# A change to a kernel

A Trainium2 kernel in Tile. Each change is traced through the code before it is run; then its result is given, and at the end why.

## The inputs

From the reference program:

~~~python
D_MODEL = 1024
BATCH = 1
SEQ = 512
DEPTH = 2
GRID_W = 64
CTX_LEN = 256
HEAD_DIM = 64
MIX_WIDTH = D_MODEL
A_HEADS = MIX_WIDTH // (2 * HEAD_DIM)
A_WIDTH = A_HEADS * HEAD_DIM
DECAY_LORA = 64
ICLR_LORA = 64
GATE_LORA = 128
B_HEADS = MIX_WIDTH // (2 * HEAD_DIM)
B_KV_HEADS = 2
WINDOW = 128
BLOCK = 128
C_HEADS = MIX_WIDTH // (2 * HEAD_DIM)
NA_KH = 8
NA_KW = 16
NA_QC = 16
NA_KC = 32
D_HEADS = MIX_WIDTH // (2 * HEAD_DIM)
D_KV_HEADS = 2
D_FF = 4 * D_MODEL
ROPE_BASE = 10000.0
NORM_EPS = 1e-6
GN_EPS = 64e-5
NEG_INF = -1e30
ATTN_SCALE = HEAD_DIM ** -0.5
N_EVEN = (DEPTH + 1) // 2
N_ODD = DEPTH // 2
A_IN = 3 * A_WIDTH + 2 * DECAY_LORA + 2 * ICLR_LORA + GATE_LORA
B_IN = (B_HEADS + 2 * B_KV_HEADS) * HEAD_DIM
C_IN = 3 * C_HEADS * HEAD_DIM
D_IN = (D_HEADS + 2 * D_KV_HEADS) * HEAD_DIM
EVEN_IN = A_IN + B_IN
ODD_IN = C_IN + D_IN
kernel_name = "hybrid_rwkv7_window_natten_gqa_diffusion_trunk"
~~~

The reference program's inputs, by name, type and shape:

~~~text
x: float32 [1, 512, 1024]
c: float32 [1, 1024]
ctx: float32 [1, 256, 1024]
c_ctx: float32 [1024]
w_ada: float32 [2, 1024, 6144]
b_ada: float32 [2, 6144]
g_pre_mix: float32 [2, 1024]
g_post_mix: float32 [2, 1024]
g_pre_ff: float32 [2, 1024]
g_post_ff: float32 [2, 1024]
w_in_even: float32 [1, 1024, 2688]
w_in_odd: float32 [1, 1024, 2304]
w_out: float32 [2, 1024, 1024]
w_ff1: float32 [2, 1024, 4096]
w_ff2: float32 [2, 4096, 1024]
a_mu_prev: float32 [1, 1920]
a_mu_next: float32 [1, 1920]
a_w0: float32 [1, 2, 512]
a_w2: float32 [1, 2, 64, 512]
a_a0: float32 [1, 2, 512]
a_a2: float32 [1, 2, 64, 512]
a_g2: float32 [1, 128, 512]
a_k_k: float32 [1, 512]
a_k_a: float32 [1, 512]
a_r_k: float32 [1, 8, 64]
a_gn_w: float32 [1, 512]
a_gn_b: float32 [1, 512]
b_sink: float32 [1, 8]
c_rpb: float32 [1, 8, 15, 31]
d_q_gain: float32 [1, 64]
d_k_gain: float32 [1, 64]
~~~

## The kernel

This version passes the check below. Parts that the changes do not touch are left out, as marked.

~~~python
import math
from contextlib import ExitStack, contextmanager
import numpy as np
import concourse.bass as bass
import concourse.tile as tile
from concourse import bass_utils, mybir
from concourse._compat import with_exitstack
F32 = mybir.dt.float32
F32R = mybir.dt.float32r
AF = mybir.ActivationFunctionType
ALU = mybir.AluOpType
AX = mybir.AxisListType
PSUM = bass.MemoryType.PSUM
DRAM = bass.MemoryType.DRAM
D = 1024
KT = 8
L = 512
CTX = 256
T = L + CTX
# ... lines 20 to 26 stand in the diff
NP = 8
NCH = 12
FWD = [8, 9, 10, 11] + list(range(8))
BWD = [11, 10, 9, 8] + list(range(7, -1, -1))
VEC = {}
_n = 0
for _name, _w in [("c", 8), ("cc", 8), ("bada0", 48), ("bada1", 48), ("gpm", 16), ("gqm", 16), ("gpf", 16), ("gqf", 16),
# ... lines 34 to 45 left out
def constants():
# ... lines 47 to 49 left out
    blk = (p[:, None] // 64 == p[None, :] // 64).astype(np.float32)
# ... lines 51 to 56 left out
    up = p[:, None] >= 64
# ... lines 58 to 60 left out
    tok = np.arange(L)
# ... lines 62 to 72 left out
    nm = np.zeros((128, 3, 256), np.float32)
    for i, m in enumerate((0, 1, 3)):
        qc = 16 * m + p % 16
        ws = np.clip(qc - 8, 0, 48)[:, None]
# ... lines 77 to 83 left out
ROT = np.concatenate([np.arange(16), 32 + np.arange(16), 16 + np.arange(16), 48 + np.arange(16)])
E_ROT = [1920 + 128 * j for j in range(4)] + [2432]
O_ROT = [2048] + [1536 + 128 * j for j in range(4)]
def layout(i):
# ... lines 88 to 96 left out
    def put(name, a):
        vec[:, VEC[name]] = a
# ... lines 99 to 109 left out
    put("ka", fm(f["a_k_a"][0]))
    put("rk", fm(f["a_r_k"][0]))
    put("gnw", fm(f["a_gn_w"][0]))
    put("gnb", fm(f["a_gn_b"][0]))
    put("qg", np.tile(f["d_q_gain"][0][ROT], 2)[:, None])
    put("kg", np.tile(f["d_k_gain"][0][ROT], 2)[:, None])
# ... lines 116 to 121 stand in the diff
        "cT": np.ascontiguousarray(f["ctx"][0].T.reshape(KT, 128, CTX).transpose(1, 0, 2)),
        "vec": vec,
        "wada": np.ascontiguousarray(f["w_ada"].reshape(2, 4, 2, 128, 12, 512).transpose(0, 4, 1, 3, 2, 5)),
        "we": mt(f["w_in_even"][0], E_COL, E_ROT),
        "wo_in": mt(f["w_in_odd"][0], O_COL, O_ROT),
        "wout": np.stack([mt(f["w_out"][l], range(0, 1024, 128)) for l in range(2)]),
        "wf1": np.stack([mt(f["w_ff1"][l], range(0, 4096, 128)) for l in range(2)]),
        "wf2": np.ascontiguousarray(f["w_ff2"].reshape(2, NFF, 128, D)),
# ... lines 130 to 136 stand in the diff
        "rot": rot,
    }
NAMES = ["xT", "cT", "vec", "wada", "we", "wo_in", "wout", "wf1", "wf2", "lw2", "la2", "lg2", "rpb", "con", "scan", "nm", "rot"]
# ... lines 140 to 142 left out
def trunk(ctx: ExitStack, tc: tile.TileContext, xT, cT, vec_d, wada, we, wo_in, wout, wf1, wf2, lw2_d, la2_d, lg2_d,
          rpb_d, con_d, scan_d, nm_d, rot_d, out, dbg=None):
    nc = tc.nc
    V, S, G, PE = nc.vector, nc.scalar, nc.gpsimd, nc.tensor
    tt, ts, stt = V.tensor_tensor, V.tensor_scalar, V.scalar_tensor_tensor
    def act(o, i, f=AF.Copy, **k):
        return S.activation(o, i, f, **k)
    def pool(name, bufs=1, **k):
        return tc.tile_pool(name=name, bufs=bufs, reuse_waits="tile", **k)
# ... lines 152 to 157 stand in the diff
    nc.sync.dma_start(vec, vec_d)
    C = {k: con[:, s] for k, s in CON.items()}
    VV = {k: vec[:, s] for k, s in VEC.items()}
    ident = C["ident"]
    def dump(name, ap, off=0):
        if dbg is not None and name in dbg:
# ... lines 164 to 173 left out
    def one():
        return PS[0].tile([128, 512], F32, name="x1")
    def wide():
        return PS[1].tile([128, 1024], F32, name="b2")
    def aux():
# ... lines 179 to 181 left out
        tt(o_lo, x, o_hi.bitcast(F32), op=ALU.subtract)
    class Stream:
        def __init__(self, wp, srcs, raws, n, cols=None):
            self.wp, self.srcs, self.raws, self.n = wp, srcs, raws, n
            self.raw, self.got, self.taken = [], [], 0
        def load(self):
            while len(self.raw) < len(self.srcs) and len(self.raw) < len(self.got) + self.raws:
                t = self.wp.tile([128, KT, 128], F32, name="w_raw", bufs=self.raws)
                src = self.srcs[len(self.raw)]
                nc.sync.dma_start(t if len(src.shape) == 3 else t.rearrange("p a b -> p (a b)"), src)
                self.raw.append(t)
        def ahead(self, n):
            while len(self.got) < min(len(self.srcs), self.taken + n):
                self.load()
                hi = self.wp.tile([128, KT, 128], F32R, name="w_hi", bufs=self.n)
                lo = self.wp.tile([128, KT, 128], F32R, name="w_lo", bufs=self.n)
                split(hi, lo, self.raw[len(self.got)])
                self.raw[len(self.got)] = None
                self.got.append((hi, lo))
            self.load()
        def take(self):
            self.ahead(1)
            self.taken += 1
            return self.got[self.taken - 1]
    def chain(o, pairs):
        for n, (a, b) in enumerate(pairs):
            PE.matmul(o, a, b, start=n == 0, stop=n == len(pairs) - 1)
    def three(ah, al, bh, bl, n):
        return [x for k in range(n) for x in ((ah(k), bh(k)), (ah(k), bl(k)), (al(k), bh(k)))]
# ... lines 211 to 213 left out
        nt = n // 128
# ... lines 215 to 217 left out
        ms = sp.tile([128, 8], F32, name="ms")
        ts(ms[:, :nt], pc[:, :nt], 1.0 / D, 1e-6, op0=ALU.mult, op1=ALU.add)
        rs = sp.tile([128, 8], F32, name="rs")
# ... lines 221 to 228 left out
    def square_sum(pl, h, sq, nb=1):
        act(sq, h, AF.Square)
        acc = pl.tile([128, 256], F32, name="nacc", bufs=nb)
# ... lines 232 to 242 left out
    def residual(pl, l, sub, c, o, acc, h, store, nxt=None):
        n = h.shape[2]
        res = []
        yield from rstd_bcast(acc, n, res)
        for m in range(KT):
            stt(o[:, m], o[:, m], go[:, l, sub, c, m:m + 1], res[0][:, :n], op0=ALU.mult, op1=ALU.mult)
            if m % 4 == 3:
                tt(h[:, m - 3:m + 1], h[:, m - 3:m + 1], o[:, m - 3:m + 1], op=ALU.add)
                yield
        store()
        if nxt:
            l, sub, uh, ul, tok = nxt
            acc = square_sum(pl, h, o)
            yield
            yield
            yield from rstd_bcast(acc, n, res)
            yield from modulated(pl, h, res[1], n, l, sub, c, uh, ul, tok)
    si = cp.tile([128, KT, 2], F32, name="si")
    th = cp.tile([128, 16], F32, name="th")
    cc = vec[:, 0:16]
    act(th, cc, AF.Tanh, scale=0.5)
    ts(th, th, 0.5, 0.5, op0=ALU.mult, op1=ALU.add)
# ... lines 265 to 271 left out
                w = wa.tile([128, 2, 512], F32, name="w_raw")
                eng.dma_start(w, todo.pop(0))
                got.append(w)
        for _ in range(n - 1):
# ... lines 276 to 309 left out
    def utiles(pl, w=T):
        return ([pl.tile([128, w], F32R, name=f"uh{k}") for k in range(KT)],
                [pl.tile([128, w], F32R, name=f"ul{k}") for k in range(KT)])
    scr = dp.tile([21, 128, T], F32, name="scr")
    hsc = dp.tile([128, KT, T], F32, name="hsc")
    mixd = dp.tile([KT, 128, T], F32, name="mixd")
# ... lines 316 to 318 left out
    om = cp.tile([128, 15], F32, name="om")
    tt(om, VV["mup"], VV["mun"], op=ALU.add)
    ts(om, om, -1.0, 1.0, op0=ALU.mult, op1=ALU.add)
    def heads_rstd(pl, x, n, ops, out, name="t0", bufs=2, **k):
        nt = n // 128
        sq = pl.tile([128, T], F32, name=name, bufs=bufs)
# ... lines 325 to 343 left out
    def product(w, uh, ul, a, b, step=8):
        hi, lo = w
        ps = one()
        pairs = three(lambda k: hi[:, k, :], lambda k: lo[:, k, :], lambda k: uh[k][:, a:b], lambda k: ul[k][:, a:b], KT)
        for j, (x, y) in enumerate(pairs):
            PE.matmul(ps[:, 0:b - a], x, y, start=j == 0, stop=j == len(pairs) - 1)
            if j % step == step - 1 and j < len(pairs) - 1:
                yield
        return ps
    def columns(W, ms, uh, ul, done, parts=lambda m: ((0, L), (L, T))):
        for m in ms:
            w = W.take()
            for n, (a, b) in enumerate(parts(m)):
                ps = yield from product(w, uh, ul, a, b)
                if n == 0:
                    W.ahead(1)
                done(m, a, b, ps)
                yield
# ... lines 362 to 369 left out
    def rope(pl, x, rot, n=L):
# ... lines 371 to 376 left out
    def qstack(dst, x, h, n0, n1):
# ... lines 378 to 380 left out
        tt(dst[b, n0:n1], x[a, n0:n1], dst[a, n0:n1].bitcast(F32), op=ALU.subtract)
    def kstack(kh, kl, x, h, n0, n1):
        a = slice(h * 64, h * 64 + 64)
        b = slice(64 - h * 64, 128 - h * 64)
        act(kh[a, n0:n1], x[a, n0:n1])
# ... lines 386 to 453 stand in the diff
                    vals = None
                    yield
# ... lines 456 to 462 stand in the diff
                yield
            elif it == "flush":
                while soft or vals:
                    yield from advance(None)
# ... lines 467 to 471 left out
    def units(us, n):
        items = None
        g = us[0]
        while True:
            try:
                next(g)
                yield None
            except StopIteration as e:
                items = e.value
                break
        for u in range(len(us)):
            g, nxt = (us[u + 1] if u + 1 < len(us) else None), None
            for it in items:
                yield it
                for _ in range(n):
                    if g is not None:
                        try:
                            next(g)
                        except StopIteration as e:
                            g, nxt = None, e.value
            while g is not None:
                try:
                    next(g)
                    yield None
                except StopIteration as e:
                    g, nxt = None, e.value
            items = nxt
    def units_b(bt):
        env = {}
        def unit(jp):
            if jp == 0:
# ... lines 503 to 505 left out
                vf = bt.tile([128, T], F32, name="qf", bufs=2)
                nc.sync.dma_start(vf, scr[20])
                yield
                yield from rope(bt, kf, env["rot"])
                ks = env["ks"] = []
                for g in range(2):
                    kh = bt.tile([128, T], F32R, name=f"kh{g}")
                    kl = bt.tile([128, T], F32R, name=f"kl{g}")
# ... lines 514 to 522 stand in the diff
            qf = bt.tile([128, T], F32, name="qf", bufs=2)
            nc.sync.dma_start(qf, scr[15 + jp])
            yield
            yield from rope(bt, qf, env["rot"])
            yield
            items = []
            def stacks():
# ... lines 530 to 534 left out
                return qs, bt.tile([128, T], F32, name="om")
            held = []
            for blk in range(6):
                q0 = blk * 128
                lo, hi = (max(0, blk - 1), min(3, blk + 1)) if blk < 4 else (0, -1)
                nl = hi - lo + 1
                kbs = list(range(lo, hi + 1)) + [4, 5]
                st = 512 - nl * 128
                def score(h, ps, q0=q0, lo=lo, hi=hi, blk=blk, nl=nl, st=st):
                    if not held:
                        held.append(stacks())
                    q = held[0][0][h][:, q0:q0 + 128]
                    if nl:
                        scores(ps, st, q, kh[:, lo * 128:(hi + 1) * 128], kl[:, lo * 128:(hi + 1) * 128])
                        if blk > 0:
                            tt(ps[:, st:st + 128], ps[:, st:st + 128], C["tri"][:, 0:128], op=ALU.add)
                        if blk < 3:
# ... lines 552 to 567 stand in the diff
                env["rot"] = rot_table(dt)
                kf = dt.tile([128, T], F32, name="kf", bufs=2)
                nc.sync.dma_start(kf, scr[0])
                vf = dt.tile([128, T], F32, name="kf", bufs=2)
                nc.sync.dma_start(vf, scr[1])
# ... lines 573 to 575 left out
                yield from rope(dt, kf, env["rot"])
                yield
                ks = env["ks"] = []
                for g in range(2):
                    kh = dt.tile([128, T], F32R, name="kh", bufs=2)
                    kl = dt.tile([128, T], F32R, name="kl", bufs=2)
# ... lines 582 to 590 stand in the diff
            qf = dt.tile([128, L], F32, name="qf", bufs=2)
            nc.sync.dma_start(qf, scr[2 + jp][:, :L])
            yield
            yield from head_norm(dt, qf, VV["qg"], L)
            yield
            yield from rope(dt, qf, env["rot"])
            ts(qf, qf, 0.125, None, op0=ALU.mult)
            yield
            qs = []
            for h in range(2):
                q = dt.tile([128, L], F32R, name="qs", bufs=4)
# ... lines 602 to 608 stand in the diff
                def score(h, ps, q0=q0):
# ... lines 610 to 633 stand in the diff
            ks, qs = [], []
            for h in range(2):
                a = slice(h * 64, h * 64 + 64)
                b = slice(64 - h * 64, 128 - h * 64)
                q = ct.tile([128, L], F32R, name="qs", bufs=4)
# ... lines 639 to 641 left out
                tt(qv[b], qfv[a], qv[a].bitcast(F32), op=ALU.subtract)
                kh = ct.tile([128, T], F32R, name="kh", bufs=4)
                kl = ct.tile([128, T], F32R, name="kl", bufs=4)
                kstack(kh, kl, kf, h, 0, T)
# ... lines 646 to 671 stand in the diff
                def score(h, ps, m=m, s0=s0):
                    kh, kl = ks[h]
                    kh3 = kh[:, :L].rearrange("p (r c) -> p r c", c=64)
                    kl3 = kl[:, :L].rearrange("p (r c) -> p r c", c=64)
                    q = qs[h][:, m * 128:(m + 1) * 128]
# ... lines 677 to 697 stand in the diff
        lw2 = rc.tile([128, 512], F32, name="lw2")
        la2 = rc.tile([128, 512], F32, name="la2")
# ... lines 700 to 729 left out
        ts(gl, gl, 0.5, 0.5, op0=ALU.mult, op1=ALU.add)
        return lg2, gl
    def prep(p, R, rt, iv, sts, vks, res, wait):
# ... lines 733 to 746 left out
        for d in range(2):
# ... lines 748 to 775 left out
            if d == 0:
                yield FRONT
                st, vk = sts[p % 2], vks[p % 2]
                XI = st.tile([128, NCH, 2, 64], F32, name="XI")
# ... lines 780 to 786 left out
                BK = [st.tile([128, NCH, 128], F32, name=f"bk{d}") for d in range(2)]
# ... lines 788 to 829 left out
            pr = iv.tile([128, 256], F32, name="pr")
# ... lines 831 to 846 left out
        for _ in wait():
            n += 1
            yield QUIET
        for _ in range(n, NP):
# ... lines 851 to 868 left out
    def mix_state(sc):
        SS = [sc.tile([128, 2, 128], F32, name=f"S{i}") for i in range(2)]
        ZZ = [sc.tile([128, 2, 2, 2, 64], F32, name=f"Z{i}") for i in range(2)]
# ... lines 872 to 875 left out
    def chunks(p, y, ct, pch, bufs, res):
        SS, ZZ, BD = bufs
        AR, BK, XI, v, vr, wc, kds = res[p]
        nxt = {}
# ... lines 880 to 891 left out
            Gs = ct.tile([128, 2, 2, 128], F32, name="Gs", bufs=4)
            tt(Gs, pg, C["mg"].rearrange("p (d t) -> p d t", d=2).unsqueeze(2).to_broadcast([128, 2, 2, 128]), op=ALU.mult)
            nxt["G", i] = Gs
        def pre_t(ii):
# ... lines 896 to 899 left out
            bt = ct.tile([128, 2, 2, 128], F32, name="bt", bufs=2)
            act(bt, pt)
            nxt["t", ii] = bt
        def pre_v(ii):
            Zt = ZZ[ii % 2]
            pv = one()[:, 0:256].rearrange("p (s f) -> p s f", s=2)
# ... lines 906 to 922 left out
        St = None
        chb = None
        for i in range(NCH):
            ii, s = divmod(i, 2)
            Gs, bt = nxt["G", i], nxt["t", ii]
            cd = (FWD[i], BWD[i])
            Zt = ZZ[ii % 2][:, s]
            cha = pch.tile([128, 512], F32, name="cha", bufs=2)
            chb = pch.tile([128, 512], F32, name="chb")
            pr, py, pu, pd = cha[:, 0:128], cha[:, 128:256], chb[:, 0:128], chb[:, 128:384]
            if i:
                for d in range(2):
                    PE.matmul(pr[d * 64:d * 64 + 64, 0:128], AR[d][:, cd[d], 0:64], St[:, d, :], start=True, stop=False)
            for h in range(2):
                for d in range(2):
                    PE.matmul(pr[d * 64:d * 64 + 64, h * 64:h * 64 + 64], Gs[:, d, h, 0:64], Zt[:, d, h, :], start=not i, stop=not i or h == 1)
            rr = ct.tile([128, 128], F32, name="rr")
            act(rr, pr)
            if i + 2 < NCH:
                pre_g(i + 2)
                if s == 1 and ii + 2 < 6:
# ... lines 944 to 990 left out
        sq = ct.tile([128, T], F32, name="t", bufs=2)
# ... lines 992 to 1005 left out
        tt(yv, yv, r12.unsqueeze(2).to_broadcast([128, 12, 64]), op=ALU.mult)
        yield
        pt = wide()
# ... lines 1009 to 1018 left out
    def drain(*gs, fill=lambda: None):
        gs = list(gs)
# ... lines 1021 to 1037 left out
    with psum(4, 1), pool("pat", 2, space=PSUM) as pat, pool("wp", side="right") as wp, pool("ub", 1, side="right") as ub:
        uh, ul = utiles(ub)
        ms = [19, 20, 15, 16, 17, 18] + list(range(15))
        W = Stream(wp, [we[m] for m in ms], 2, 2)
        PS[2] = pat
        with pool("ini", 1, side="right") as ip, pool("wa", 8, side="right") as wa0:
# ... lines 1044 to 1049 left out
            drain(ada(wa0, 8, one, [(0, q) for q in range(4)], nc.sync))
# ... lines 1051 to 1058 left out
        R = mix_setup(mixs[1].enter_context(pool("rc")))
        btx = ExitStack()
        with pool("po", 1, side="right") as pp:
# ... lines 1062 to 1065 left out
                    cur[m] = pp.tile([128, T], F32, name="po", bufs=2)
# ... lines 1067 to 1081 left out
            while next(cg, "end") != "end":
                n += 1
                due += RATE1 if ab else RATE2
                while due >= 1:
# ... lines 1086 to 1090 left out
                    if ab is None and n > 6 * 12 + 3:
                        if first is None:
                            mix_lora(R)
                            first = prep(0, R, rt, iv, sts, vks, res, lambda: waits[0]())
# ... lines 1095 to 1101 left out
            if first is None:
                mix_lora(R)
                first = prep(0, R, rt, iv, sts, vks, res, lambda: waits[0]())
    p3w = {"x": ctx.enter_context(ExitStack())}
    with ExitStack() as p2:
# ... lines 1107 to 1109 left out
        bufs = mix_state(mx)
# ... lines 1111 to 1125 left out
        for p in range(4):
            cg, ahead, n = go_, [], 0
            def behind():
# ... lines 1129 to 1132 left out
                if p < 3:
                    waits[0] = last
# ... lines 1135 to 1173 left out
        for _ in mix_out(3, ys[1], gate, tl, res):
            next(ag, None)
        m = 0
        for _ in ag:
# ... lines 1178 to 1190 left out
    GROUPS = [(0, slice(0, 256)), (0, slice(256, 512)), (1, slice(512, 768))]
    pend = []
    def tick():
        if pend and next(pend[0], pend) is pend:
            pend.pop(0)
# ... lines 1196 to 1202 stand in the diff
        uh, ul = utiles(ub, w)
        def matmuls(o, pairs):
            step = 12 if o.shape[-1] <= 256 else 6
            for n, (a, b) in enumerate(pairs):
# ... lines 1207 to 1212 stand in the diff
            def mixed(gi):
# ... lines 1214 to 1221 stand in the diff
            nm = mixed(0)
            for gi, (c, tok) in enumerate(groups):
                mh, ml = nm
                h = op.tile([128, KT, 256], F32, name="h", bufs=2)
                nc.sync.dma_start(h, hin(c, tok))
                o = op.tile([128, KT, 256], F32, name="o", bufs=2)
                acc = op.tile([128, 256], F32, name="acc", bufs=2)
                for m in range(KT):
# ... lines 1230 to 1239 left out
                    else:
                        sq = op.tile([128, 256], F32, name="sq")
# ... lines 1242 to 1247 left out
                    if m == 3 and gi + 1 < len(groups):
                        nm = mixed(gi + 1)
                def store(h=h, tok=tok):
                    nc.scalar.dma_start(hsc[:, :, tok], h)
# ... lines 1252 to 1254 left out
            def up(fs, j, tok):
                a, b = tok.start, tok.stop
                hi, lo = f1[j]
                ps = one()
                matmuls(ps[:, 0:b - a], three(lambda k: hi[:, k, :], lambda k: lo[:, k, :],
                                              lambda k: uh[k][:, tok], lambda k: ul[k][:, tok], KT))
                fh, fl = fs[j]
                rl = fsp.tile([128, 512], F32, name="rl", bufs=2)
                r = rl[:, 0:b - a]
                act(r, ps[:, 0:b - a], AF.Relu)
                act(fh[:, tok], r, AF.Square)
                tt(r, r, r, op=ALU.mult)
                tt(fl[:, tok], r, fh[:, tok].bitcast(F32), op=ALU.subtract)
# ... lines 1268 to 1273 stand in the diff
            W.ahead(1)
            for tok in ([GROUPS[0][1], GROUPS[1][1]] if l else parts):
                while len(pend) > (tok.stop < w):
# ... lines 1277 to 1329 stand in the diff
        p3.enter_context(psum(6, 0, 2))
        ubx = ctx.enter_context(ExitStack())
        ub = ubx.enter_context(pool("ub1", 1, side="right"))
        u1 = []
        def into(tok):
            if not u1:
                u1.extend(utiles(ub, T))
            return (1, 0, u1[0], u1[1], tok)
        g = out_ff(0, W, ub, into)
        next(g)
        if dbg and "h0" in dbg:
            for _ in g:
                pass
            nc.sync.dma_start(dbg["h0"], hsc.rearrange("p k t -> k p t"))
# ... lines 1344 to 1387 stand in the diff
                    c["k"] = at.tile([128, T], F32, name="ck", bufs=2)
                act(c["k"][:, a:b], ps[:, :n])
            elif m < 14:
                if a == 0:
                    c["w"] = at.tile([128, 4, 8, 32], F32, name="vw", bufs=2)
                    pr_ = ps.rearrange("p (r c) -> p r c", c=64)
                    for i in range(4):
                        s0 = min(max(16 * i - 8, 0), 32)
                        if i % 2:
                            V.tensor_copy(c["w"][:, i], pr_[:, :, s0:s0 + 32])
                        else:
                            act(c["w"][:, i], pr_[:, :, s0:s0 + 32])
                else:
                    c["c"] = at.tile([128, CTX], F32, name="vc", bufs=2)
                    act(c["c"], ps[:, :n])
# ... lines 1403 to 1410 stand in the diff
            nonlocal W5
            if cgs and 4 - len(cgs) < begun + 2 and next(cgs[0], "end") == "end":
                cgs.pop(0)
                if not cgs:
                    colx.close()
                    ubx.close()
                    wp5 = p5.enter_context(pool("wp5", side="right"))
                    W5 = ffstream(wp5, 1)
        for _ in range(6):
            step()
        def need(pr):
            while "q" not in cols.get(pr, ()):
                step()
            return [cols[pr][x] for x in "kqwc"]
        def started(pr):
# ... lines 1426 to 1436 stand in the diff
            n += 1
            if n % 2 == 0:
                step()
            if W5 and n % 4 == 0:
                W5.ahead(min(8, len(W5.got) + 1))
        while W5 is None:
            step()
# ... lines 1444 to 1454 stand in the diff
    arrs = layout(inputs)
    nc = bacc.Bacc("TRN2", target_bir_lowering=False, num_devices=1)
    arrays, args = {}, []
    for name in NAMES:
        a = np.ascontiguousarray(arrs[name])
        arrays[f"in_{name}_dram"] = a
        args.append(nc.dram_tensor(f"in_{name}_dram", a.shape, mybir.dt.from_np(a.dtype), kind="ExternalInput").ap())
# ... lines 1462 to 1467 left out
~~~

## The check

Each version is built for the chip and then run in the instruction-level simulator with its race detector on. The run must end, and the outputs must be finite and agree with the reference within bounds. A version can fail by a data race, a semaphore race, a deadlock, NaN or inf, wrong values, a read of memory that it has not written, or a refusal by the build. The simulator fills memory that was never written with NaN and refuses most reads of bytes that still belong to an earlier tile. Tile gives a tile its slot at its first write; tiles of one tag take their slots in the order in which the code first writes them, while other ready work may be reordered; a deadlock over slots is found when the kernel is built.

## Change 1, to the kernel above

~~~diff
--- before.py
+++ after.py
@@ -20,7 +20,7 @@
 NFF = 32
 NEG = -1.0e30
 EM05 = math.exp(-0.5)
-RATE1, RATE2, RATE3, RATE4 = 2.0, 1.5, 1.9, 1.2
+RATE1, RATE2, RATE3, RATE4 = 2.0, 1.5, 1.8, 1.2
 QUIET = "quiet"
 FRONT = "front"
 QS = 21
@@ -116,6 +116,7 @@
     put("sink", np.broadcast_to(f["b_sink"][0][None], (128, 8)))
     rpb = np.zeros((8, 15, 63), f["c_rpb"].dtype)
     rpb[:, :, 16:47] = f["c_rpb"][0][:, ::-1, ::-1]
+    rpb = np.stack([np.stack([rpb[:, :, c + 8 * m:c + 8 * m + 32] for c in range(16)], 1) for m in range(3)], 1)
     con, scan, nm, rot = constants()
     return {
         "xT": np.ascontiguousarray(f["x"][0].T.reshape(KT, 128, L).transpose(1, 0, 2)),
@@ -130,7 +131,7 @@
         "lw2": np.ascontiguousarray(f["a_w2"][0].reshape(128, 512)),
         "la2": np.ascontiguousarray(f["a_a2"][0].reshape(128, 512)),
         "lg2": np.ascontiguousarray(f["a_g2"][0].reshape(128, 512)),
-        "rpb": rpb,
+        "rpb": np.ascontiguousarray(rpb),
         "con": con,
         "scan": scan,
         "nm": nm,
@@ -152,6 +153,7 @@
     cp = ctx.enter_context(pool("cp"))
     sp = ctx.enter_context(pool("sp", 4))
     dp = ctx.enter_context(pool("dp", space=DRAM))
+    ctx.enter_context(tc.manual_schedule(engines={mybir.EngineType.DVE}))
     con = cp.tile([128, NCON], F32, name="con")
     nc.sync.dma_start(con, con_d)
     vec = cp.tile([128, NVEC], F32, name="vec")
@@ -386,68 +388,61 @@
         act(kh[b, n0:n1], x[a, n0:n1])
         tt(kl[a, n0:n1], x[a, n0:n1], kh[a, n0:n1].bitcast(F32), op=ALU.subtract)
         tt(kl[b, n0:n1], x[a, n0:n1], kh[a, n0:n1].bitcast(F32), op=ALU.subtract)
-    def vsplit(pl, vfm, name, nt=6):
-        vh = pl.tile([128, nt, 128], F32R, name=name + "h")
-        vl = pl.tile([128, nt, 128], F32R, name=name + "l")
+    def vtok(pl, vfm, nt=6):
+        v = pl.tile([128, nt, 128], F32, name="v")
         pt = wide()
         for t in range(nt):
             PE.transpose(pt[:, t * 128:(t + 1) * 128], vfm[:, t * 128:(t + 1) * 128], ident)
-        pv = pt[:, :nt * 128].rearrange("p (t f) -> p t f", f=128)
-        act(vh, pv)
-        tt(vl, pv, vh.bitcast(F32), op=ALU.subtract)
-        return vh, vl
+        act(v, pt[:, :nt * 128].rearrange("p (t f) -> p t f", f=128))
+        return v
     def scores(ps, off, qs, kh, kl):
         n = 1
         for s in kh.shape[1:]:
             n *= s
         PE.matmul(ps[:, off:off + n], qs, kh, start=True, stop=False)
         PE.matmul(ps[:, off:off + n], qs, kl, start=False, stop=True)
-    def soft_exp(pl, ps, a, b, w):
+    def soft_exp(pl, ps, a, b, w, rs):
         nm_ = sp.tile([128, 1], F32, name="nmx")
         V.tensor_reduce(nm_, ps[:, a:b], axis=AX.X, op=ALU.max, negate=True)
         P = pl.tile([128, w], F32, name="P", bufs=3)
         sm = sp.tile([128, 1], F32, name="sm")
         act(P[:, 0:b - a], ps[:, a:b], AF.Exp, bias=nm_, accum_out=sm)
-        rs = sp.tile([128, 1], F32, name="rsm")
         V.reciprocal(rs, sm)
-        Dg = pl.tile([128, 128], F32, name="Dg", bufs=3)
-        ts(Dg, ident, rs, None, op0=ALU.mult)
-        return P, Dg
-    def soft_t(P, Dg, n, PTh, PTl, mk):
+        return P
+    def soft_t(P, n, PT, mk):
         h = (n + 1) // 2 if n > 4 else n
         for k0, k1 in ((0, h), (h, n)):
             if k1 > k0:
                 pt = mk()
                 for kb in range(k0, k1):
-                    PE.matmul(pt[:, (kb - k0) * 128:(kb - k0 + 1) * 128], P[:, kb * 128:(kb + 1) * 128], Dg, start=True, stop=True)
-                pv = pt[:, :(k1 - k0) * 128].rearrange("p (k q) -> p k q", q=128)
-                act(PTh[:, k0:k1], pv)
-                tt(PTl[:, k0:k1], pv, PTh[:, k0:k1].bitcast(F32), op=ALU.subtract)
+                    PE.transpose(pt[:, (kb - k0) * 128:(kb - k0 + 1) * 128], P[:, kb * 128:(kb + 1) * 128], ident)
+                act(PT[:, k0:k1], pt[:, :(k1 - k0) * 128].rearrange("p (k q) -> p k q", q=128))
     def attend(pl, items, mk, nmax):
         soft, vals = None, None
         def probs(h):
-            Pd, n, pts = soft[0][h], soft[1][3], soft[2]
-            PTh = pl.tile([128, nmax, 128], F32R, name=f"PTh{h}")
-            PTl = pl.tile([128, nmax, 128], F32R, name=f"PTl{h}")
-            soft_t(*Pd, n, PTh, PTl, mk)
-            pts.append((PTh, PTl))
+            (P, _), n, pts = soft[0], soft[1][3], soft[2]
+            PT = pl.tile([128, nmax, 128], F32, name=f"PT{h}")
+            soft_t(P[h], n, PT, mk)
+            pts.append(PT)
         def values():
-            (_, _, _, n, vh, vl, put), pts = vals
+            (_, _, _, n, v, put), pts, rs = vals
             po = mk()
+            for k in range(n):
+                for h in range(2):
+                    PE.matmul(po[h * 64:h * 64 + 64, 0:128], v(h, k), pts[h][:, k], start=k == 0, stop=k == n - 1)
             for h in range(2):
-                PTh, PTl = pts[h]
-                chain(po[0:64, h * 128:h * 128 + 128],
-                      three(lambda k: vh(h, k), lambda k: vl(h, k), lambda k: PTh[:, k], lambda k: PTl[:, k], n))
-            for h in range(2):
-                put(h, po[0:64, h * 128:h * 128 + 128])
+                PE.transpose(po[h * 64:h * 64 + 64, 128:256], rs[:, h:h + 1].to_broadcast([128, 64]), ident)
+            rb = pl.tile([128, 128], F32, name="rb")
+            act(rb, po[:, 128:256])
+            put(po[:, 0:128], rb)
         def advance(it):
             nonlocal soft, vals
-            new = [] if it else None
+            new = ([], sp.tile([128, 2], F32, name="rsm")) if it else None
             for h in range(2):
                 if it:
                     ps = wide()
                     it[0](h, ps)
-                    new.append(soft_exp(pl, ps, it[1], it[2], nmax * 128 + 4))
+                    new[0].append(soft_exp(pl, ps, it[1], it[2], nmax * 128 + 4, new[1][:, h:h + 1]))
                     yield
                 if h == 0 and vals:
                     values()
@@ -456,7 +451,7 @@
                 if soft:
                     probs(h)
                     yield
-            vals = (soft[1], soft[2]) if soft else None
+            vals = (soft[1], soft[2], soft[0][1]) if soft else None
             soft = (new, it, []) if it else None
         for it in items:
             if it is None:
@@ -514,9 +509,9 @@
                     kstack(kh, kl, kf, g, 0, T)
                     ks.append((kh, kl))
                     yield
-                env["v"] = vsplit(bt, vf, "v")
+                env["v"] = vtok(bt, vf)
                 yield
-            vh, vl = env["v"]
+            v = env["v"]
             g = jp // 2
             gs = slice(g * 64, g * 64 + 64)
             kh, kl = env["ks"][g]
@@ -552,16 +547,15 @@
                             tt(ps[:, 384:512], ps[:, 384:512], C["tri"][:, 128:256], op=ALU.add)
                     scores(ps, 512, q, kh[:, L:T], kl[:, L:T])
                     V.tensor_copy(ps[:, 768:769], VV["sink"][:, 2 * jp + h:2 * jp + h + 1])
-                def put(h, po, q0=q0, last=blk == 5):
+                def put(po, rb, q0=q0, last=blk == 5):
                     o = held[0][1]
-                    act(o[h * 64:h * 64 + 64, q0:q0 + 128], po)
-                    if last and h:
+                    tt(o[:, q0:q0 + 128], po, rb, op=ALU.mult)
+                    if last:
                         nc.scalar.dma_start(mixd[4 + jp], o)
-                items.append((score, st, 769, nl + 2, lambda h, k, kbs=kbs: vh[:, kbs[k], gs],
-                              lambda h, k, kbs=kbs: vl[:, kbs[k], gs], put))
+                items.append((score, st, 769, nl + 2, lambda h, k, kbs=kbs: v[:, kbs[k], gs], put))
             return items
         return [unit(jp) for jp in range(4)]
-    def units_d(dt, scr):
+    def units_d(dt, scr, out):
         env = {}
         def unit(jp):
             if jp == 0:
@@ -582,9 +576,9 @@
                     kstack(kh, kl, kf, g, 0, T)
                     ks.append((kh, kl))
                     yield
-                env["v"] = vsplit(dt, vf, "v")
+                env["v"] = vtok(dt, vf)
                 yield
-            vh, vl = env["v"]
+            v = env["v"]
             g = jp // 2
             gs = slice(g * 64, g * 64 + 64)
             kh, kl = env["ks"][g]
@@ -602,7 +596,7 @@
                 qstack(q, qf, h, 0, L)
                 qs.append(q)
                 yield
-            o = dt.tile([128, L], F32, name="om", bufs=2)
+            o = out[:, 4 + jp]
             items = []
             for blk in range(4):
                 q0 = blk * 128
@@ -610,24 +604,20 @@
                     q = qs[h][:, q0:q0 + 128]
                     scores(ps, 0, q, kh[:, 0:L], kl[:, 0:L])
                     scores(ps, L, q, kh[:, L:T], kl[:, L:T])
-                def put(h, po, q0=q0, last=blk == 3):
-                    act(o[h * 64:h * 64 + 64, q0:q0 + 128], po)
-                    if last and h:
-                        nc.scalar.dma_start(mixd[4 + jp][:, :L], o)
-                items.append((score, 0, T, 6, lambda h, k: vh[:, k, gs], lambda h, k: vl[:, k, gs], put))
+                def put(po, rb, q0=q0):
+                    tt(o[:, q0:q0 + 128], po, rb, op=ALU.mult)
+                items.append((score, 0, T, 6, lambda h, k: v[:, k, gs], put))
             return items
         return [unit(jp) for jp in range(4)]
-    def units_c(ct, nm, need, begun, mk):
+    def units_c(ct, nm, need, begun, mk, out):
         def unit(pr):
             bias = []
             for h in range(2):
                 hd = 2 * pr + h
                 bs = ct.tile([128, 3, 256], F32, name=f"bias{h}", bufs=2)
-                for i, o_ in enumerate((0, -8, -16)):
-                    for r in range(8):
-                        src = bass.AP(tensor=rpb_d.tensor, offset=rpb_d.offset + hd * 15 * 63 + r * 63 - o_,
-                                      ap=[[1, 16], [63, 8], [1, 32]])
-                        nc.sync.dma_start(bs[16 * r:16 * r + 16, i, :].rearrange("p (t k) -> p t k", k=32), src)
+                for i in range(3):
+                    src = bass.AP(tensor=rpb_d.tensor, offset=rpb_d.offset + (hd * 3 + i) * 16 * 480, ap=[[32, 8], [480, 16], [1, 256]])
+                    nc.sync.dma_start(bs[:, i, :], src)
                 bias.append(bs)
             yield
             kf, qf, vw, vc = need(pr)
@@ -646,26 +636,21 @@
                 qs.append(q)
                 ks.append((kh, kl))
                 yield
-            VH = ct.tile([128, 10, 128], F32R, name="VH", bufs=2)
-            VL = ct.tile([128, 10, 128], F32R, name="VL", bufs=2)
+            v = ct.tile([128, 10, 128], F32, name="v", bufs=2)
             pt = wide()
             for j in range(8):
                 PE.transpose(pt[:, j * 128:(j + 1) * 128], vw[:, j // 2, (j % 2) * 4:(j % 2) * 4 + 4].rearrange("p r c -> p (r c)"), ident)
-            pv = pt.rearrange("p (t f) -> p t f", f=128)
-            act(VH[:, 0:8], pv)
-            tt(VL[:, 0:8], pv, VH[:, 0:8].bitcast(F32), op=ALU.subtract)
+            act(v[:, 0:8], pt.rearrange("p (t f) -> p t f", f=128))
             yield
             pt = mk()
             for j in range(2):
                 PE.transpose(pt[:, j * 128:(j + 1) * 128], vc[:, j * 128:(j + 1) * 128], ident)
-            pv = pt[:, 0:256].rearrange("p (t f) -> p t f", f=128)
-            act(VH[:, 8:10], pv)
-            tt(VL[:, 8:10], pv, VH[:, 8:10].bitcast(F32), op=ALU.subtract)
+            act(v[:, 8:10], pt[:, 0:256].rearrange("p (t f) -> p t f", f=128))
             begun(pr)
             yield
             for h in range(2):
-                tt(bias[h], bias[h], nm, op=ALU.add)
-            o = ct.tile([128, L], F32, name="om", bufs=2)
+                G.tensor_tensor(bias[h], bias[h], nm, op=ALU.add)
+            o = out[:, pr]
             items = []
             for m in range(4):
                 s0 = min(max(16 * m - 8, 0), 32)
@@ -677,21 +662,17 @@
                     scores(ps, 0, q, kh3[:, :, s0:s0 + 32], kl3[:, :, s0:s0 + 32])
                     scores(ps, 256, q, kh[:, L:T], kl[:, L:T])
                     tt(ps[:, 0:256], ps[:, 0:256], bias[h][:, (0, 1, 1, 2)[m], ::-1], op=ALU.add)
-                def put(h, po, m=m):
-                    act(o[h * 64:h * 64 + 64].rearrange("p (r c) -> p r c", c=64)[:, :, 16 * m:16 * m + 16],
-                        po.rearrange("p (r c) -> p r c", c=16))
-                    if m == 3 and h:
-                        nc.scalar.dma_start(mixd[pr][:, :L], o)
-                def vof(V_, m=m):
-                    return lambda h, k: V_[:, 2 * m + k if k < 2 else 6 + k, h * 64:h * 64 + 64]
-                items.append((score, 0, 512, 4, vof(VH), vof(VL), put))
+                def put(po, rb, m=m):
+                    c16 = lambda a: a.rearrange("p (r c) -> p r c", c=16)
+                    tt(o.rearrange("p (r c) -> p r c", c=64)[:, :, 16 * m:16 * m + 16], c16(po), c16(rb), op=ALU.mult)
+                items.append((score, 0, 512, 4, lambda h, k, m=m: v[:, 2 * m + k if k < 2 else 6 + k, h * 64:h * 64 + 64], put))
             return items
         return [unit(pr) for pr in range(4)]
     def ffstream(wp, l):
         srcs = [wout[l, m] for m in range(KT)]
         for b in range(8):
             srcs += [w[l, 4 * b + j] for w in (wf1, wf2) for j in range(4)]
-        return Stream(wp, srcs + ([wo_in[m] for m in range(4)] if l == 0 else []), 2, 8)
+        return Stream(wp, srcs + ([wo_in[m] for m in range(6)] if l == 0 else []), 2, 8)
     NT0 = 4
     c3 = lambda a: a.rearrange("p (c t) -> p c t", t=64)
     def mix_setup(rc):
@@ -1196,7 +1177,7 @@
     def flush():
         while pend:
             tick()
-    def out_ff(l, W, ub, nxt):
+    def out_ff(l, W, ub, nxt, om=None):
         groups = GROUPS[:2] if l else GROUPS
         w = 512 if l else T
         hin = (lambda c, tok: hsc[:, :, tok]) if l else (lambda c, tok: cT if c else xT[:, :, tok])
@@ -1207,6 +1188,16 @@
                 PE.matmul(o, a, b, start=n == 0, stop=n == len(pairs) - 1)
                 if n % step == step - 1:
                     tick()
+        own = ExitStack()
+        oa = None
+        def down(m, tok, fs, f2, first=False):
+            ps = one()[:, 0:tok.stop - tok.start]
+            matmuls(ps, three(lambda k: f2[k][0][:, m, :], lambda k: f2[k][1][:, m, :],
+                              lambda k: fs[k][0][:, tok], lambda k: fs[k][1][:, tok], 4))
+            if first:
+                act(oa[:, m, tok], ps)
+            else:
+                tt(oa[:, m, tok], ps, oa[:, m, tok], op=ALU.add)
         with pool("op", 1, side="right") as op:
             mx = ExitStack()
             mp = mx.enter_context(pool("mp", 1, side="right"))
@@ -1214,8 +1205,11 @@
                 mh = mp.tile([128, KT, 256], F32R, name="mh", bufs=2)
                 ml = mp.tile([128, KT, 256], F32R, name="ml", bufs=2)
                 for k in (4, 0):
-                    mr = mp.tile([128, 4, 256], F32, name="mr")
-                    nc.sync.dma_start(mr, mixd[k:k + 4, :, groups[gi][1]].rearrange("k p t -> p k t"))
+                    if om is None:
+                        mr = mp.tile([128, 4, 256], F32, name="mr")
+                        nc.sync.dma_start(mr, mixd[k:k + 4, :, groups[gi][1]].rearrange("k p t -> p k t"))
+                    else:
+                        mr = om[:, k:k + 4, groups[gi][1]]
                     split(mh[:, k:k + 4], ml[:, k:k + 4], mr)
                 return mh, ml
             ws = []
@@ -1268,6 +1262,8 @@
             def ftiles():
                 return [(fsp.tile([128, w], F32R, name=f"fh{j}"), fsp.tile([128, w], F32R, name=f"fl{j}")) for j in range(4)]
             parts = [slice(0, 512)] if l else [slice(0, 512), slice(512, 768)]
+            if l:
+                oa = own.enter_context(pool("oap")).tile([128, KT, w], F32, name="oa")
             fsx = ExitStack()
             fsp = fsx.enter_context(pool("fsp", 1))
             fs = ftiles()
@@ -1277,53 +1273,56 @@
                     tick()
                 for j in range(4):
                     up(fs, j, tok)
-                    W.ahead(j + 1)
+                    if not l or tok.stop == w:
+                        W.ahead(j + 1)
+                if l:
+                    if tok.start == 0:
+                        f2 = [W.take() for _ in range(4)]
+                    for m in range(KT):
+                        down(m, tok, fs, f2, True)
             flush()
         with pool("fp", 1, side="right") as fp:
-            oa = fp.tile([128, KT, w], F32, name="oa")
-            for blk in range(8):
+            if not l:
+                oa = fp.tile([128, KT, w], F32, name="oa")
+            for blk in range(l, 8):
                 if blk:
                     f1 = [W.take() for _ in range(4)]
                     fs = ftiles()
+                if 0 < blk < 7:
                     for j in range(4):
                         for tok in parts:
                             up(fs, j, tok)
                         W.ahead(min(4, j + 1))
                 f2 = [W.take() for _ in range(4)]
-                def down(m, tok):
-                    ps = one()[:, 0:tok.stop - tok.start]
-                    matmuls(ps, three(lambda k: f2[k][0][:, m, :], lambda k: f2[k][1][:, m, :],
-                                      lambda k: fs[k][0][:, tok], lambda k: fs[k][1][:, tok], 4))
-                    if blk == 0:
-                        act(oa[:, m, tok], ps)
-                    else:
-                        tt(oa[:, m, tok], ps, oa[:, m, tok], op=ALU.add)
                 if blk < 7:
                     for m in range(KT):
                         for tok in parts:
-                            down(m, tok)
+                            down(m, tok, fs, f2, blk == 0)
                         W.ahead(min(4, m // 2 + 1))
-                else:
-                    for gi, (c, tok) in enumerate(groups):
-                        h = fp.tile([128, KT, 256], F32, name="h", bufs=2)
-                        nc.sync.dma_start(h, hsc[:, :, tok])
-                        acc = fp.tile([128, 256], F32, name="acc", bufs=2)
-                        for m in range(KT):
-                            down(m, tok)
-                            if m == 0:
-                                act(acc, oa[:, m, tok], AF.Square)
-                            else:
-                                sq = fp.tile([128, 256], F32, name="sq", bufs=2)
-                                act(sq, oa[:, m, tok], AF.Square)
-                                tt(acc, acc, sq, op=ALU.add)
-                            if m % 2:
-                                W.ahead(min(4, gi * 4 + m // 2 + 1))
-                        def store(h=h, tok=tok):
-                            nc.scalar.dma_start(out[:, :, tok].rearrange("k p t -> p k t") if l else hsc[:, :, tok], h)
-                        pend.append(residual(fp, l, 1, c, oa[:, :, tok], acc, h, store, nxt(tok) if nxt else None))
+                    continue
+                for gi, (c, tok) in enumerate(groups):
+                    h = fp.tile([128, KT, 256], F32, name="h", bufs=2)
+                    nc.sync.dma_start(h, hsc[:, :, tok])
+                    for j in range(4):
+                        up(fs, j, tok)
+                        if gi == len(groups) - 1:
+                            W.ahead(j + 1)
+                    acc = fp.tile([128, 256], F32, name="acc", bufs=2)
+                    for m in range(KT):
+                        down(m, tok, fs, f2)
+                        if m == 0:
+                            act(acc, oa[:, m, tok], AF.Square)
+                        else:
+                            sq = fp.tile([128, 256], F32, name="sq", bufs=2)
+                            act(sq, oa[:, m, tok], AF.Square)
+                            tt(acc, acc, sq, op=ALU.add)
+                    def store(h=h, tok=tok):
+                        nc.scalar.dma_start(out[:, :, tok].rearrange("k p t -> p k t") if l else hsc[:, :, tok], h)
+                    pend.append(residual(fp, l, 1, c, oa[:, :, tok], acc, h, store, nxt(tok) if nxt else None))
             fsx.close()
             yield
             flush()
+        own.close()
     vscr = dp.tile([6, 128, T], F32, name="vscr")
     with ExitStack() as p3:
         W = p3w["W"]
@@ -1344,44 +1343,42 @@
             return
         with pool("po", 1) as pp:
             ws = [W.take() for _ in range(4)]
-            po = [pp.tile([128, T], F32, name=f"po{m}") for m in range(4)]
-            for c, tok in GROUPS:
-                while c == 1 and pend:
-                    tick()
-                for m in range(2 if c else 4):
-                    p = product(ws[m], *u1, tok.start, tok.stop, 12)
-                    while True:
-                        try:
-                            next(p)
-                            tick()
-                        except StopIteration as e:
-                            act(po[m][:, tok], e.value[:, 0:256])
-                            tick()
-                            break
-            for m in range(4):
-                n = T if m < 2 else L
-                nc.scalar.dma_start(vscr[m][:, :n], po[m][:, :n])
+            po = [pp.tile([128, T], F32, name=f"po{m}") for m in range(6)]
+            for ms, gs in ((range(4), GROUPS[:2]), ((4, 5), GROUPS[:2]), ((0, 1), GROUPS[2:])):
+                for c, tok in gs:
+                    while c == 1 and pend:
+                        tick()
+                    for m in ms:
+                        if m == len(ws):
+                            ws.append(W.take())
+                        p = product(ws[m], *u1, tok.start, tok.stop, 12)
+                        while True:
+                            try:
+                                next(p)
+                                tick()
+                            except StopIteration as e:
+                                act(po[m][:, tok], e.value[:, 0:256])
+                                tick()
+                                break
+                        if tok.stop == (T if m < 2 else L):
+                            nc.scalar.dma_start(vscr[m][:, :tok.stop], po[m][:, :tok.stop])
             for _ in g:
                 pass
     p3w["x"].close()
     with ExitStack() as p5:
         atx, dtx, colx, pss = (p5.enter_context(ExitStack()) for _ in range(4))
+        om1 = p5.enter_context(pool("om1")).tile([128, KT, L], F32, name="om")
         at = atx.enter_context(pool("at", 1))
         dt = dtx.enter_context(pool("dt", 1))
         pss.enter_context(psum(2, 2, 2))
         wp4 = colx.enter_context(pool("wp4", side="right"))
-        ms = [4, 5] + [m + pr for pr in range(4) for m in (6, 10, 14)]
+        ms = [m + pr for pr in range(4) for m in (6, 10, 14)]
         W4 = Stream(wp4, [wo_in[m] for m in ms], 2, 3)
         nm = at.tile([128, 3, 256], F32, name="nm")
         nc.sync.dma_start(nm, nm_d)
         cols = {}
         def done4(m, a, b, ps):
             n = b - a
-            if m < 6:
-                po = at.tile([128, L], F32, name="cq", bufs=2)
-                act(po, ps[:, :n])
-                nc.scalar.dma_start(vscr[m][:, :L], po)
-                return
             c = cols.setdefault((m - 6) % 4, {})
             if m < 10:
                 if a == 0:
@@ -1403,8 +1400,8 @@
             else:
                 c["q"] = at.tile([128, L], F32, name="cq", bufs=2)
                 act(c["q"], ps[:, :n], scale=0.125)
-        cgs = [columns(W4, ms_, *u1, done4, lambda m: ((0, L),) if m < 6 or m >= 14 else ((0, L), (L, T)))
-               for ms_ in [ms[:2]] + [ms[2 + 3 * pr:5 + 3 * pr] for pr in range(4)]]
+        cgs = [columns(W4, ms_, *u1, done4, lambda m: ((0, L),) if m >= 14 else ((0, L), (L, T)))
+               for ms_ in [ms[3 * pr:3 * pr + 3] for pr in range(4)]]
         W5 = None
         begun = 0
         def step():
@@ -1426,11 +1423,11 @@
             nonlocal begun
             begun = pr + 1
         def items():
-            yield from units(units_d(dt, vscr), 2)
+            yield from units(units_d(dt, vscr, om1), 2)
             yield "flush"
             dtx.close()
             with pool("cc", 1) as cc:
-                yield from units(units_c(cc, nm, need, started, aux), 2)
+                yield from units(units_c(cc, nm, need, started, aux, om1), 1)
                 yield "flush"
         n = 0
         for _ in attend(at, items(), aux, 6):
@@ -1444,11 +1441,11 @@
         pss.close()
         atx.close()
         if dbg and "mix1" in dbg:
-            nc.sync.dma_start(dbg["mix1"], mixd)
+            nc.sync.dma_start(dbg["mix1"].rearrange("k p t -> p k t")[:, :, :L], om1)
             return
         p5.enter_context(psum(6, 0, 2))
         ub = p5.enter_context(pool("ub5", 1, side="right"))
-        for _ in out_ff(1, W5, ub, None):
+        for _ in out_ff(1, W5, ub, None, om1):
             pass
 def kernel(**inputs):
     import concourse.bacc as bacc
~~~

### Trace

1. Hunks in order.
 - RATE3 goes from 1.9 to 1.8.
 - `rpb` is restacked on the host to five dims.
 - `manual_schedule` is entered for DVE.
 - `vsplit` becomes `vtok`: one F32 tile "v".
 - `soft_exp` writes into a passed `rs`. `Dg` goes. `soft_t` transposes unnormalised P.
 - `values` accumulates both heads in one `po`, transposes a broadcast `rs`, and multiplies through `rb`.
 - `units_b/d/c` get new tuples and `put`. d and c write `om1` instead of `mixd`.
 - The bias DMA has a new source pattern; the mask add moves to GpSimd.
 - `ffstream` gains two `wo_in` blocks.
 - `out_ff` gets `om`, `oap`, a hoisted `down`, a fused block 0 for l=1, and block 7 by group.
 - The `po` phase does six columns; W4 loses two. `units_c` pacing goes from 2 to 1.

2. Bias values. Old: partition 16r+c, element (t,k) is `rpb[hd, r+t, 8i+c+k]`. The new host array has shape (8,3,16,15,32) with entry [hd,m,c,row,k] = rpb[hd,row,c+8m+k]. The last slice is c=15, m=2: 31 to 63, inside 63. The DMA offset `(hd * 3 + i) * 16 * 480` uses 15·32 = 480. Pattern [[32,8],[480,16],[1,256]] gives c·480 + r·32 + x, and x = 32t+k lands on row r+t. Maximum 7·32+255 = 479, inside one c block. Order r, c matches partition 16r+c. The source is [8,16,256] and the destination `bs[:, i, :]` is [128,256]. Element counts agree (32768) and the SBUF side steps partitions only in dim 0. Whether the builder demands equal dims is not shown; the Trainium skill does not say.

3. Mask add: `G.tensor_tensor(bias[h], bias[h], nm)`. All operands are SBUF F32 of shape [128,3,256], so the rule that GpSimd cannot touch PSUM is kept. DVE reads `bias` later in `score`, a tracked dependency.

4. Attend tuples. `new` is (list, rsm); `soft` is (new, it, []); `vals` is (it, pts, rsm). `probs` unpacks `(P, _)`, and `soft[1][3]` is still n in the six-tuple. `values` unpacks six fields. For `advance(None)`, `new` is None and is not indexed. "rsm" has four slots; live at once are new, soft and vals, three. P has three slots: new P0 is the third, `probs(0)` reads old P0, then new P1 takes its slot. PT0 and PT1 have one slot each; `values()` at h=0 reads both before `probs(0)` writes. "rb" is written and consumed in one call.

5. PSUM in `values`. Is there a clash of two groups open in one bank? Head 0 writes partitions 0–63, head 1 64–127; their `start` at k=0 clears whole quadrants 0–1 and 2–3 respectively. The PSUM page of the Trainium skill states that groups in different quadrants of one bank are independent. The row tile is the full 128 partitions for both, so the row-tile hazard does not arise. Transposes into columns 128:256 come after both groups stop; they clear bits, not data.

6. Normalisation. Out[j,q] of `PE.transpose(..., rs[:, h:h + 1].to_broadcast([128, 64]), ident)` is rs[q], so `rb` holds 1/sum for query q on head h's 64 rows. `tt(o, po, rb)` has one PSUM input and one SBUF input, as allowed. In `units_b` P covers 769−st columns including the sink; n·128 = 768−st columns are transposed, and the sink stays only in the sum. This equals the old scaled form. P is at most 1, so nothing overflows. v and PT are both F32, so the dropped hi/lo split loses no accuracy.

7. `units_c.put`: `o` is `out[:, pr]`, [128,512]; the 16m slice gives [128,8,16], matching c16(po) and c16(rb). v index 2m+k for k<2, else 6+k, reaches 8 and 9. All four m cover every column. `units_d` fills rows 4–7. So `om1` is complete before `mixed(0)` reads `om[:, 4:8, 0:256]`.

8. Weight slots for l=1, eight slots. Indices 0–7 wout, 8–11 f1, 12–15 f2. At tok 0, f2 reuses slots of 4–7, whose uses are already emitted. `W.ahead(j+1)` runs only when tok.stop is 512; index 16+j reuses 8+j right after `up(fs, j, ...)`, its last reader. Middle, block 1: f1 16–19, f2 20–23 reuse 12–15, read by both `down` passes. Block 7: f1 64–67, f2 68–71 reuse 60–63, whose reads are in block 6. At l=0 the last group's `W.ahead(j+1)` reuses 64+j after its last `up`. For l=0, 72–75 come that way; 76 and 77, taken at m=4 and 5, reuse 68 and 69 after all `down` calls. No write precedes the last read of its slot.

9. `oa` first write. l=1: `down(..., True)` for both toks over 8 m covers 512 columns; `range(1, 8)` then adds blocks 1–7. l=0: block 0 has `first`, blocks 1–7 add. `if 0 < blk < 7` skips `up` in block 7, which is done per group. fs columns are written before that group's `down`. `f2` exists at tok 256 since it was taken at tok 0.

10. Is u1 written before the first product on tok 0? The old block 7 gave 8 ticks per group (12 pairs, step 12), so 16 before product tok 0 and 24 before tok 1. The new gives 16 per group (eight from four 24-pair `up` calls), so 32 before tok 0. All of the first two residuals but the second's last `modulated` half fitted in 24. Context columns wait on `while c == 1 and pend`.

11. `vscr` stores: m=2..5 when stop is 512, m=0,1 when stop is 768; all six are written once and `units_d` reads 0..5. `step` now holds 4 generators, so `4 - len(cgs)` is the pair index from 0. `need(2)` has begun=2, and 2 < 4, so no endless loop. Pair 2 may write only once begun is 1, after unit 0's reads are emitted.

12. Space. om1 adds 16 KiB. `at` loses about 7 KiB and `dt` about 7, so a net rise of about 2 there. In the l=1 `op` phase: om1 16, oap 16, fsp 20, ub5 32, W5 72, op 36 = 192 KiB plus temporaries. The l=0 `fp` phase already had fsp 28, ub 48, W 72, fp 45 = 193 plus the same kind. Closing `mx` before `fsp` is in left-out lines. Pools nest: oap under fsp, closed after it, after `flush()`.

13. DVE program order. It deadlocks only if a DVE write claims a slot whose last read is emitted later. Steps 4, 8 and 11 found none in printed lines; `chunks` and `prep` are partly left out, and there this cannot be settled. RATE3's use is also left out.

14. Weighing: no certain fault was met. The riskiest new access is the one-bank `po` with two heads, closed by `po[h * 64:h * 64 + 64, 0:128]` in separate quadrants. Left over are a slot deadlock from fixed DVE order in unseen lines, and a builder refusal of the unequal DMA shapes. The forecast is a pass.

Verdict before the run: it passes the check (chance of passing: 73 in 100).

### Result

The version deadlocked.

~~~text
DeadlockException: Deadlock detected!
Tile h_13482 (needed by I-13483, InstDMACopy from kernel.py::1305) is waiting for a slot of tag 'h' (without tag= or offset=, a tile's tag is its name) of pool 'fp' (bufs=2); all of that tag's slots are held by h_12886, h_13159.
Tile w_raw_13525 (needed by I-13526, InstDMACopy from kernel.py::193) is waiting for a slot of tag 'w_raw' (without tag= or offset=, a tile's tag is its name) of pool 'wp3' (bufs=2); all of that tag's slots are held by w_raw_12878, w_raw_12884.
Tile w_hi_13521 (needed by I-13523, InstActivation from kernel.py::150) is waiting for a slot of tag 'w_hi' (without tag= or offset=, a tile's tag is its name) of pool 'wp3' (bufs=8); all of that tag's slots are held by w_hi_12634, w_hi_12696, w_hi_12758, w_hi_12820, w_hi_12862, w_hi_12868, w_hi_12874, w_hi_12880.
Tile uh0_13143 (needed by I-13363, InstActivation from kernel.py::150) is waiting for a slot of tag 'uh0' (without tag= or offset=, a tile's tag is its name) of pool 'ub1' (bufs=1); all of that tag's slots are held by uh0_8229.
Tile x1_13484 (needed by I-13485, InstMatmult from kernel.py::1188) is waiting for a slot of tag 'x1' (without tag= or offset=, a tile's tag is its name) of pool 'ps0' (bufs=6); all of that tag's slots are held by x1_13348, x1_13381, x1_13414, x1_13431, x1_13448, x1_13465.
If the tiles on a line above must be live at the same time, raise bufs= for their tag or give some of them another tag.
  line 1460, in kernel: with tile.TileContext(nc) as tc:
~~~

## Trying a fix

In block 7 at l=0 the change calls `up` group by group. `into` makes u1 with `utiles(ub, T)` in the pool, bufs=1, that already holds out_ff's own `uh`. So uh0_13143 needs uh0_8229 freed, which takes the last group's `up`. Group 0's `residual` writes u1 in ticks of group 1: I-13363 precedes that group's I-13485. The fixed DVE order likely then stalls at a modulation operation behind I-13363, so the six x1 banks and h_12886 stay held, and I-13485 cannot run. w_hi_13521 waits for a block 7 f1 slot that the same `up` reads. Step 10 counted ticks, not this slot. A second u1 slot costs 48 KiB; running every l=0 `up` before the first `pend.append` costs none. At l=1 `nxt` is None.

~~~diff
--- before.py
+++ after.py
@@ -1289,5 +1289,5 @@
                     f1 = [W.take() for _ in range(4)]
                     fs = ftiles()
-                if 0 < blk < 7:
+                if 0 < blk < 8 - l:
                     for j in range(4):
                         for tok in parts:
@@ -1305,6 +1305,7 @@
                     nc.sync.dma_start(h, hsc[:, :, tok])
                     for j in range(4):
-                        up(fs, j, tok)
-                        if gi == len(groups) - 1:
+                        if l:
+                            up(fs, j, tok)
+                        if gi == 0:
                             W.ahead(j + 1)
                     acc = fp.tile([128, 256], F32, name="acc", bufs=2)
~~~

At l=0 every read of the old `uh` now precedes the first write of u1. Weights 72 to 75 reuse 64 to 67 after their last `up`; at l=1 that call finds no source left. Ticks fall back to eight per group, 16 before product tok 0 and 24 before tok 1, as in the passing kernel. The main risk is a fault in the later attention or l=1 phase that this deadlock hid. Chance of passing: 77 in 100.

The patched version was refused by the build.

~~~text
DOES NOT COMPILE: (Matmult: I-992)Source Kernel "kernel:"File "kernel.py",line 434 [INTERNAL_ERROR] [NCC_IBIR151] PSUM partition on transpose matrix multiplication outputs must be 0, got partition 64 instead!
[cut]
~~~

### A second try, on top of the first

The first try's fault is gone: Tile reports no deadlock, and a fault it hid now shows. The compiler's verifier refuses Matmult I-992: this float32 transpose must write from PSUM partition 0, and it starts at 64. The message's trace is cut, but its rule is whole. In `values`, `PE.transpose(po[h * 64:h * 64 + 64, 128:256], ...)` starts at 64 for h = 1. The change added it; step 6 checked only its values. The other printed transposes write all partitions. The repair has to put 1/sum on both halves of `rb`. A plain matmul of the broadcast `rs` with `ident` gives the sum over k of rs[k] times ident[k, q], which is rs[q], and head 1's value matmuls already write at 64.

~~~diff
--- before.py
+++ after.py
@@ -432,5 +432,5 @@
                     PE.matmul(po[h * 64:h * 64 + 64, 0:128], v(h, k), pts[h][:, k], start=k == 0, stop=k == n - 1)
             for h in range(2):
-                PE.transpose(po[h * 64:h * 64 + 64, 128:256], rs[:, h:h + 1].to_broadcast([128, 64]), ident)
+                PE.matmul(po[h * 64:h * 64 + 64, 128:256], rs[:, h:h + 1].to_broadcast([128, 64]), ident, start=True, stop=True)
             rb = pl.tile([128, 128], F32, name="rb")
             act(rb, po[:, 128:256])
~~~

A matmul may write at partition 64, as `chunks` and the values already do. Every product but one is zero, so each output should hold rs[q] to fp32 matmul accuracy. Its start flag clears bits only after both value groups have stopped, so their sums stay. The risks are a refusal of the step-0 broadcast as stationary operand, or of some other line that the verifier has not reached. Chance of passing: 82 in 100.

The patched version passed the check.

The pass shows that the two patches together satisfy the check; the patched version was not run on a chip. Both cure: `up` before any residual frees the slot, and a matmul may write at 64. Given up is block 7's grouping of `up` at l=0. One transpose of both heads' sums from partition 0 is an alternative. In the first try, "that group's I-13485" is the last group's; the stalled modulation operation is a guess at left-out lines.

## Why change 1 failed

The rule on slots comes from the message, the fixed DVE order from the added `tc.manual_schedule(engines={mybir.EngineType.DVE})`: work queued behind a blocked instruction cannot free what that instruction waits for. Before the change, block 7 emitted every `up` ahead of any residual, and DVE was free.

The second rule is the compiler's: the PSUM output of a float32 transpose on PE, as here, starts at partition 0. The old `values` held no transpose.

On a chip. The build stops while the instructions are being ordered, so no program exists and nothing reaches a chip.

The trace in hindsight. Step 10 missed the fault: it asked only "Is u1 written before the first product on tok 0?" and counted ticks. It never asked whose slot u1 takes. The printed `u1.extend(utiles(ub, T))`, the single-buffer pool `"ub1"`, and `for j in range(4): up(fs, j, tok)` inside the group loop show the conflict. Its tick counts stand: eight from `up`, eight from `down`.

Step 9 saw that block 7's `up` moved into the groups and checked for that move only that `fs` is written before `down`.

Step 13 used too narrow a rule, "only if a DVE write claims a slot whose last read is emitted later". In the message ACT claims the slot; it is enough that DVE work depends on that write and stands ahead of the adds. Step 14 then placed the slot danger in unseen lines, though the clash over u1's slot is printed.

Steps 5 and 6 checked the bits and values of the `rs` transposes but not where their output starts. Step 14 called `po` closed by separate quadrants. That holds for the value matmuls, while the transpose for h = 1 was refused.

The DMA shapes left open in steps 2 and 14 were no fault: the patched version keeps them and passes.

To carry over. When an engine's order is fixed and reads of a tile move later, list every later tile that needs its slot, including those written by pended generators. Check that no instruction on that engine depending on the new tile stands ahead of work the old tile's last reader needs, such as freeing PSUM slots. Check also that the output of each float32 transpose on PE starts at PSUM partition 0.
